# A change to a kernel

A Trainium2 kernel in raw Bass. Each change is traced through the code before it is run; then its result is given, and at the end why.

## The inputs

From the reference program:

~~~python
D_MODEL = 1024
BATCH = 1
SEQ = 512
DEPTH = 2
CONF_WIDTH = D_MODEL // 4
CONF_KERNEL = 31
SC_WIDTH = D_MODEL // 4
SC_KERNEL = 3
ATTN_WIDTH = D_MODEL // 2
ATTN_HEADS = 4
V_HEAD_DIM = ATTN_WIDTH // ATTN_HEADS
QK_HEAD_DIM = V_HEAD_DIM // 2
D_MIX = CONF_WIDTH + SC_WIDTH + ATTN_WIDTH
QK_WIDTH = ATTN_HEADS * 2 * QK_HEAD_DIM
IN_WIDTH = 2 * CONF_WIDTH + 3 * SC_WIDTH + 2 * QK_WIDTH + ATTN_WIDTH
D_FF = -(-8 * D_MODEL // (3 * 256)) * 256
ROPE_THETA = 10000.0
Q_BLOCK = 128
EPS = 1e-6
kernel_name = "hybrid_conformer_shortconv_diffattn_encoder"
_drawn_inputs = setup_inputs
def setup_inputs(seed: int = 0) -> dict:
    key = jax.random.key(seed)
    ks = jax.random.split(key, 24)
    f32 = jnp.float32
    nrm = lambda k, shape, s: jax.random.normal(k, shape, f32) * s
    gain = lambda k, shape: 1.0 + 0.02 * jax.random.normal(k, shape, f32)
    L, D = DEPTH, D_MODEL
    return {
        "x": nrm(ks[0], (BATCH, SEQ, D), 1.0),
        "c": nrm(ks[1], (BATCH, D), 1.0),
        "positions": jnp.arange(SEQ, dtype=jnp.int32),
        "norm1_g": gain(ks[2], (L, D)),
        "norm2_g": gain(ks[3], (L, D)),
        "w_ada": nrm(ks[4], (L, D, 6 * D), D ** -0.5),
        "b_ada": nrm(ks[5], (L, 6 * D), 0.02),
        "w_in": nrm(ks[6], (L, D, IN_WIDTH), D ** -0.5),
        "conv_a_w": nrm(ks[7], (L, CONF_KERNEL, CONF_WIDTH), CONF_KERNEL ** -0.5),
        "conv_a_b": nrm(ks[8], (L, CONF_WIDTH), 0.02),
        "conv_a_norm_g": gain(ks[9], (L, CONF_WIDTH)),
        "conv_b_w": nrm(ks[10], (L, SC_KERNEL, SC_WIDTH), SC_KERNEL ** -0.5),
        "sc_norm_g": gain(ks[11], (L, SC_WIDTH)),
        "q_norm_g": gain(ks[12], (L, QK_HEAD_DIM)),
        "k_norm_g": gain(ks[13], (L, QK_HEAD_DIM)),
        "lam_q1": nrm(ks[14], (L, QK_HEAD_DIM), 0.1),
        "lam_k1": nrm(ks[15], (L, QK_HEAD_DIM), 0.1),
        "lam_q2": nrm(ks[16], (L, QK_HEAD_DIM), 0.1),
        "lam_k2": nrm(ks[17], (L, QK_HEAD_DIM), 0.1),
        "attn_norm_g": gain(ks[18], (L, V_HEAD_DIM)),
        "w_out": nrm(ks[19], (L, D_MIX, D), D_MIX ** -0.5),
        "w_gate_up": nrm(ks[20], (L, D, 2 * D_FF), D ** -0.5),
        "w_down": nrm(ks[21], (L, D_FF, D), D_FF ** -0.5),
    }
def setup_inputs(seed=0):
    import zlib
    import numpy as np
    out = dict(_drawn_inputs(seed))
    spreads = {}
    factors = {'norm1_g': 3.996,
     'norm2_g': 3.196,
     'conv_a_b': 8.0,
     'conv_a_norm_g': 8.0,
     'sc_norm_g': 6.792,
     'q_norm_g': 8.0,
     'k_norm_g': 8.0,
     'lam_q1': 3.444,
     'lam_k1': 4.079,
     'lam_q2': 3.376,
     'lam_k2': 4.519,
     'attn_norm_g': 6.126}
    for name, (base, spread) in spreads.items():
        noise = np.random.default_rng([zlib.crc32(name.encode()), seed]).standard_normal(out[name].shape)
        drawn = base * np.exp(spread * noise) if base else spread * noise
        out[name] = __import__('jax').numpy.asarray(drawn.astype(out[name].dtype))
    for name, factor in factors.items():
        out[name] = (out[name] * factor).astype(out[name].dtype)
    return out
~~~

## The kernel

This version passes the check below. Parts that the changes do not touch are left out, as marked.

~~~python
from contextlib import ExitStack
import numpy as np
import concourse.bass as bass
from concourse import mybir
F32 = mybir.dt.float32
F32R = mybir.dt.float32r
I32 = mybir.dt.int32
ALU = mybir.AluOpType
ACT = mybir.ActivationFunctionType
AX_X = mybir.AxisListType.X
P = 128
D = 1024
T = 512
L = 2
KC = D // P
# ... lines 16 to 20 left out
PAD_A = TAPS_A // 2
PAD_B = TAPS_B // 2
HEADS = 4
# ... lines 24 to 27 left out
FF = 2816
FC = FF // P
EPS = 1e-6
ROPE_THETA = 10000.0
UE = 1024
RING = 4
RAW = 2
N_AK, N_Q, N_V, N_B, N_OUT, N_GU = 8, 4, 4, 6, 8, 2 * FC
# ... lines 36 to 40 left out
U_B = U_V + N_V
U_OUT = U_B + N_B
U_GU = U_OUT + N_OUT
U_DOWN = U_GU + N_GU
N_LATE = 2
# ... lines 46 to 52 stand in the diff
COMB_Y, COMB_Z, COMB_X, COMB_V = range(4)
SUM_1, SUM_3, SUM_2, SUM_4 = range(4)
SUM_OF = {1: SUM_3, 2: SUM_2, 4: SUM_1, 6: SUM_4}
ALONE = {0: 1, 1: 2, 2: 3, 4: 4, 5: 5}
OWN_LO = {0: 1, 1: 2, 2: 3, 4: 4, 6: 5}
UNITS = U_DOWN + N_DOWN
A_AT = ((0, 2, 4, 6), (0, 1, 2, 3))
K_AT = ((1, 3, 5, 7), (4, 5, 6, 7))
DMA_FIRST, DMA_END = U_V, U_OUT + RING
DMA_MORE = (U_GU, U_GU + RING)
# ... lines 63 to 78 left out
GU_MOD_STEPS = 7
# ... lines 80 to 82 left out
C_GA = C_BA + CC
C_WB = C_GA + CC
C_GB = C_WB + CC * TAPS_B
# ... lines 86 to 89 left out
PROBS = 3
# ... lines 91 to 93 left out
TAP_SLOTS = 6
# ... lines 95 to 130 left out
def twelve_bit_parts(value, n):
    parts, rest = [], float(value)
    for _ in range(n):
        exp = np.floor(np.log2(abs(rest)))
        step = 2.0 ** (exp - 11)
# ... lines 136 to 139 left out
def encoder_kernel(nc, x_in, c_in, pos_in, freq_in, pcol_in, rows_in, ada_in, w_in, out):
    ctx = ExitStack()
    with ctx:
        top = [nc.sbuf_base]
        def place(name, shape, dt=F32, at=None):
            size = 4 * int(np.prod(shape[1:]))
            size += -size % 32
            if at is None:
                at = top[0]
                top[0] += size
            return nc.alloc_sbuf_tensor_at(name, shape, dt, offset=at), at + size
        def sb(name, shape, dt=F32):
            return place(name, shape, dt)[0]
# ... lines 153 to 158 stand in the diff
        h_lo_base = top[0]
        h_lo = sb("h_lo", [P, KC, T], F32R)
        gu_base = top[0]
        gu_hi = sb("gu_hi", [P, FC, T], F32R)
        gu_lo = sb("gu_lo", [P, FC, T], F32R)
        raw = sb("raw", [P, RAW, UE])
        w_hi = sb("w_hi", [P, RING, UE], F32R)
        w_lo = sb("w_lo", [P, RING, UE], F32R)
        rstd_base = top[0]
        rstd = sb("rstd", [P, 2, T])
        wa = sb("work_a", [P, 2, T])
        wb = sb("work_b", [P, 2, T])
        sq_base = top[0]
        sq_sum = sb("sq_sum", [P, T])
        cb_base = top[0]
# ... lines 174 to 202 left out
        at = gu_base
        ua, at = place("ua", [P, CC, T + 2 * PAD_A], at=at)
        uc, at = place("uc", [P, CC, T], at=at)
        hb, at = place("hb", [P, CC, T + 2 * PAD_B], at=at)
        yb, at = place("yb", [P, CC, T], at=at)
        rope_base = at
        tn, at = place("tn", [P, 2, T], at=at)
        tb, at = place("tb", [P, 2, T], at=at)
        ta, at = place("ta", [P, 2, T], at=at)
        prob, _ = place("prob", [P, PROBS, 2, T], at=rope_base)
        qk_base = at
        qk, at = place("qk", [P, 2, NT, T], at=at)
        w_t = [place(f"w_t{i}", [P, NT, T], at=qk_base + 4 * NT * T * i)[0] for i in range(2)]
        v, at = place("v", [P, NT, T], at=at)
        qt_base = at
        q_t, at = place("q_t", [P, HEADS, T], at=at)
        k_t, at = place("k_t", [P, HEADS, T], at=at)
        q_r, _ = place("q_t_hi", [P, HEADS, T], F32R, at=qt_base)
        k_r, _ = place("k_t_hi", [P, HEADS, T], F32R, at=qt_base + 4 * HEADS * T)
        oc0, _ = place("oc0", [P, T], at=sq_base)
        oc1, at = place("oc1", [P, T], at=at)
# ... lines 224 to 226 left out
        c_row, _ = place("c_row", [1, D], at=spare_base)
        tap_sum, tap_end = place("tap_sum", [P, CC, T], at=spare_base)
        tap_product, tap_end = place("tap_product", [P, TAP_SLOTS, T], at=tap_end)
        assert tap_end <= at
        q_lo, k_lo_at = place("q_t_lo", [P, HEADS, T], F32R, at=spare_base)
        k_lo, _ = place("k_t_lo", [P, HEADS, T], F32R, at=k_lo_at)
        lam_prod, at = place("lam_prod", [P, 2 * L, DQ], at=at)
        assert at <= gu_end, "the mixer's buffers fit gu"
        xg_lo, at = place("xg_lo", [P, KC, T], F32R, at=gu_base + 8 * T)
        xg_hi, at = place("xg_hi", [P, KC, T], F32R, at=at)
        late_w, at = place("late_w", [P, N_LATE, UE], at=at)
# ... lines 238 to 252 stand in the diff
        turns, at = place("turns", [P, NT, HALF, len(TERMS)], at=rope_base)
        whole, at = place("whole_turns", [P, NT, HALF, len(TERMS)], at=at)
        ang, at = place("ang", [P, 5, NT, HALF], at=at)
        ang_hi, at = place("ang_hi", [P, NT, HALF], F32R, at=at)
        assert at <= qk_base
        first_ring, at = place("ada_ring_first", [P, 8, D], at=qk_base)
        assert at <= qt_base + 4 * HEADS * T
        mid_a, _ = place("ada_ring_mid_a", [P, 4, D], at=spare_base)
        mid_b, _ = place("ada_ring_mid_b", [P, 4, D], at=qt_base)
        gu_ring, at = place("ada_ring_gu", [P, 4, D], at=gu_end - 4 * 4 * D)
        assert at <= gu_end and 4 * 4 * D == 4 * T * (FC - 2 * GU_MOD_STEPS)
        late_ring, at = place("ada_ring_late", [P, 4, D], at=h_lo_base)
        assert at <= gu_base
# ... lines 266 to 273 left out
        ps = ctx.enter_context(nc.psum_tensor("ps", [P, 8, T], F32))
# ... lines 275 to 397 left out
        s_sg = sem("ff_silu")
        s_pr = sem("ff_product")
        s_ghi = sem("gu_hi_ready")
        s_gu = sem("gu_ready")
# ... lines 402 to 405 left out
        s_ws = sem("weight_sum")
        s_qhi = sem("weight_part_hi")
        s_wqlo = sem("weight_part_lo")
        s_qp = sem("part_product")
        s_seed = sem("first_product_copied")
        s_p5 = sem("fifth_product_copied")
        s_pw = sem("common_sum_copied")
        s_gadd = sem("gate_half_summed")
# ... lines 414 to 419 stand in the diff
            else:
                before = m // 8 if m < M_GU else M_GU // 8 + (m - M_DOWN) // 8
                eng.wait_ge(s_ada[m % 8 if m < M_GU else (m - M_DOWN) % 8], 16 * (before + 1))
        def chunks_before(k):
# ... lines 424 to 426 left out
        U_S = UNITS * (L - 1) + U_GU + 2 * S_FIRST
        def part_slot(w, q, k):
            s = (7 * q + k) % (2 * RING)
            return w[:, s // 2, s % 2 * S_COL:(s % 2 + 1) * S_COL]
        def part_raw(q):
            buffers = (raw[:, 0], raw[:, 1], raw_third[:])
# ... lines 433 to 440 stand in the diff
            else:
                eng.wait_ge(s_unit, U_S + 2 * q + (1 if k == 3 else 2))
        block = ctx.enter_context(nc.Block())
        @block.sync
        def _(sp):
# ... lines 446 to 448 left out
            for i in range(KC // 2):
                sp.dma_start(xT[:, 2 * i:2 * i + 2, :], x_in[:, 2 * i:2 * i + 2, :]).then_inc(s_x[i], 16)
# ... lines 451 to 455 left out
            begin = RAW
            for l in range(L):
                end = UNITS * l + DMA_FIRST
# ... lines 459 to 464 left out
                begin = (UNITS * l + DMA_END if l else DMA_MORE[1]) + RAW
# ... lines 466 to 488 left out
            for n in range(KC):
                sp.wait_ge(s_xnew, 2 * KC * (L - 1) + KC + n + 1)
                sp.dma_start(out[n], xT[:, n, :]).then_inc(s_store, 16)
            sp.wait_ge(s_store, 16 * KC)
        @block.gpsimd
        def _(pool):
# ... lines 495 to 582 left out
            pool.dma_start(late_w[:, 0, :], w_in[U_GU]).then_inc(s_latew, 16)
# ... lines 584 to 602 left out
            for u in range(UNITS + U_V, UNITS + U_B + RING):
                add_raw(u)
            attention(1)
            add_raw(UNITS + DMA_END - 1)
            for q in range(S_PAIRS):
# ... lines 608 to 613 stand in the diff
                act.activation(w_lo[:, u % RING, :], raw[:, u % RAW, :], ACT.Copy, scale=-1.0).then_inc(s_nhi, 1)
            def split_hi(u, i=0, per=0, neg=True):
                unit_raw_wait(act, u, i, per)
                act.activation(w_hi[:, u % RING, :], raw[:, u % RAW, :], ACT.Copy).then_inc(s_whi, 1)
                if lo_by_dma(u) and neg:
                    split_neg(u)
            def step(u, i=0, per=0, split=True, neg=True):
                act.wait_ge(s_unit, u + 1 + per * i)
                if split:
                    split_hi(u + RING, i, per, neg)
            def square_x(n, k):
# ... lines 625 to 627 left out
                act.activation(wa[:, k % 2, :], xT[:, k, :], ACT.Square).then_inc(s_sq, 1)
            def square_halves(n):
# ... lines 630 to 632 left out
                act.activation(wa[:, 1, a], xT[:, KC - 1, a], ACT.Square).then_inc(s_sqhalf, 1)
                act.wait_ge(s_xnew, KC * n)
                act.activation(wa[:, 1, b], xT[:, KC - 1, b], ACT.Square).then_inc(s_sq, 1)
# ... lines 636 to 652 left out
            def conv_x_gain_hi(k):
                act.wait_ge(s_xnew, KC + k + 1)
                act.activation(h_hi[:, k, :], xT[:, k, :], ACT.Copy, scale=gain[:, 1, 0, k:k + 1]).then_inc(s_yghi, 1)
# ... lines 656 to 659 left out
            def scale_late(l, j):
                u = UNITS * l + U_GU + j
                for k in range(KC):
                    a = mod_at(SH2, k)
                    src = raw[:, u % RAW, k * P:(k + 1) * P] if l else late_w[:, j, k * P:(k + 1) * P]
# ... lines 665 to 679 left out
            def norm_hi(l, which, k):
# ... lines 681 to 685 left out
                act.activation(h_hi[:, k, :], wb[:, k % 2, :], ACT.Identity,
                               bias=mod[:, l, a:a + 1]).then_inc(s_hhi, 1)
            def norm_full(l, k):
                a = mod_at(SH2, k)
                act.activation(h_full[:, k, :], wb[:, k % 2, :], ACT.Identity,
                               bias=mod[:, l, a:a + 1]).then_inc(s_hf, 1)
            def part_hi(q, k):
                u = U_S + 2 * q
                if q and k:
                    part_done(act, q - 1, k - 1)
                elif q > 1:
                    part_done(act, q - 2, 6)
                if k in (0, 5):
                    unit_raw_wait(act, u + 1, 0, 0)
                elif k == 3:
                    unit_raw_wait(act, u, 0, 0)
                else:
                    act.wait_ge(s_ws, 4 * q + SUM_OF[k] + 1)
                hi = act.activation(part_slot(w_hi, q, k), part_source(q, k), ACT.Copy)
                if k in OWN_LO:
                    hi.then_inc(s_qhi, 1)
                else:
                    hi.then_inc(s_whi, 1)
            def gu_high(l, f):
                act.wait_ge(s_pr, FC * l + f + 1)
                act.activation(gu_hi[:, f, :], wb[:, f % 2, :], ACT.Copy).then_inc(s_ghi, 1)
            def gu_negative(f):
                act.activation(gu_lo[:, f, :], wb[:, f % 2, :], ACT.Copy, scale=-1.0).then_inc(s_gneg, 1)
            def first_parts(l):
                for k in range(4):
                    act.wait_ge(s_comb, k + 1)
                    act.activation(comb_hi[:, k], comb[:, k], ACT.Copy).then_inc(s_chi, 1)
                for j in range(4):
                    f = S_FIRST - 2 + j // 2
                    act.wait_ge(s_unit, U_S - 4 + j + 1)
                    if j % 2 == 0:
                        act.activation(wa[:, f % 2, :], ps[:, j, :], ACT.Silu).then_inc(s_sg, 1)
# ... lines 723 to 727 left out
            def seven_products(l, q):
                f = S_FIRST + q
                last = q == S_PAIRS - 1
# ... lines 731 to 734 left out
                act.activation(ps[:, B_2, 0:S_TOK], ps[:, bank, 0:S_TOK], ACT.Copy).then_inc(s_seed, 1)
# ... lines 736 to 740 left out
                act.activation(part_5[:], ps[:, B_5, 0:S_TOK], ACT.Copy).then_inc(s_p5, 1)
# ... lines 742 to 745 left out
                act.activation(part_w[:], ps[:, bank, 0:S_TOK], ACT.Copy).then_inc(s_pw, 1)
# ... lines 747 to 755 left out
                act.activation(wa[:, f % 2, :], wa[:, f % 2, :], ACT.Silu).then_inc(s_sg, 1)
# ... lines 757 to 784 left out
            def copy_v(l, t):
# ... lines 786 to 789 left out
                act.activation(v[:, t, :], ps[:, B_KV[t], :], ACT.Copy).then_inc(s_v, 1)
            def copy_k_t(l, h):
                act.wait_ge(s_ktr, HEADS * l + h + 1)
                act.activation((k_r if l else k_t)[:, h, :], ps[:, h, :], ACT.Copy).then_inc(s_kt, 1)
            def copy_q_t(l, h):
                act.wait_ge(s_qtr, HEADS * l + h + 1)
                act.activation((q_r if l else q_t)[:, h, :], ps[:, h, :], ACT.Copy).then_inc(s_qt, 1)
# ... lines 797 to 805 left out
            def scale_p0(l, it):
# ... lines 807 to 810 left out
                act.activation(p0, p0, ACT.Copy, scale=row_inv[:, it, 0:1]).then_inc(s_p0, 1)
            def copy_w_t(l, it):
# ... lines 813 to 816 left out
                act.activation(w_t[h % 2][:, :, qt * P:(qt + 1) * P],
                               ps[:, B_W, :].rearrange("p (k q) -> p k q", k=NT), ACT.Copy).then_inc(s_wt, 1)
            def copy_o(l, h):
# ... lines 820 to 822 left out
                act.activation(oc[h % 2][:], ps[:, B_O, :], ACT.Copy).then_inc(s_oc, 1)
# ... lines 824 to 841 left out
            def conv_silu(l, k):
                act.wait_ge(s_mt, KC * l + chunks_before(k + 1))
                for c in range(CC):
                    act.activation(uc[:, c, :], uc[:, c, :], ACT.Silu).then_inc(s_silu, 1)
            def y_hi(l, k):
                for z in stat_chunks(STATS[k]):
                    if z < CC:
                        act.wait_ge(s_silu, CC * l + z + 1)
                        src = uc[:, z, :]
                    else:
                        act.wait_ge(s_mt, KC * l + SCALED.index(z) + 1)
                        src = yb[:, z - CC, :] if z < 2 * CC else oc[z % 2][:]
                    act.activation(h_hi[:, z, :], src, ACT.Copy).then_inc(s_yhi, 1)
            def tap_products(first, end):
                for r in range(first, end):
                    n, c = divmod(r, CC)
                    j = TAPS_A - SCALAR_TAPS + n
                    if n == 0:
                        act.wait_ge(s_ua, CC)
                        act.wait_ge(s_pad, 4)
                        dst = tap_sum[:, c, :]
                    else:
                        dst = tap_product[:, (r - CC) % TAP_SLOTS, :]
# ... lines 865 to 869 left out
            act.activation(c_b[:].rearrange("p (b t) -> p b t", b=2), ps[:, 0:2, :], ACT.Silu).then_inc(s_cact, 1)
            for k in range(KC):
                act.wait_ge(s_x[k // 2], 16)
                act.activation(sq0[:, k, :], xT[:, k, :], ACT.Square).then_inc(s_sq, 1)
# ... lines 874 to 880 left out
            for l in range(L):
                U = UNITS * l
# ... lines 883 to 944 left out
                def beside_tile(it):
                    if it in COPY_AT:
                        c = COPY_AT.index(it)
                        act.wait_ge(s_unit, U + U_B + 2 * c + 1)
                        act.activation(yb[:, c, :], ps[:, B_B[0], :], ACT.Copy).then_inc(s_cg, 1)
# ... lines 950 to 992 left out
                late = l == L - 1
# ... lines 994 to 1004 left out
                if late:
                    norm_rstd(2 * l + 1)
                    act.wait_ge(s_lps, LATE_BEFORE[l] + N_LATE)
                    act.activation(late_bias[:], ps[:, B_LATE, 0:N_LATE * P:P], ACT.Copy).then_inc(s_lb, 1)
# ... lines 1009 to 1024 left out
                for j in range(4):
                    step(U + U_GU + j)
                    f = j // 2
                    if j == 2:
                        act.activation(wa[:, f, :], ps[:, j, :], ACT.Silu).then_inc(s_sg, 1)
                    elif j == 0:
                        if l == 0:
                            act.wait_ge(s_lps, 1)
                            act.activation(late_bias[:, 0:1], ps[:, B_LATE, 0:1], ACT.Copy).then_inc(s_lb, 1)
                        act.wait_ge(s_lb, l + 1)
                        act.wait_ge(s_late, LATE_BEFORE[l] + j + 1)
                        act.activation(wa[:, f, :], wa[:, f, :], ACT.Silu,
                                       bias=late_bias[:, j:j + 1]).then_inc(s_sg, 1)
                    else:
                        act.wait_ge(s_pr, FC * l + f + 1)
                        act.activation(gu_hi[:, f, :], wb[:, f, :], ACT.Copy).then_inc(s_ghi, 1)
                if late:
# ... lines 1042 to 1056 stand in the diff
                    for j in range(3):
                        if last or 3 * n + j < N_DOWN - 1:
                            step(U + U_DOWN + 3 * n + j, split=not last or 3 * n + j < N_DOWN - RING)
                    if not last:
                        square_x(2 * l + 2, n)
# ... lines 1062 to 1064 left out
                if not last:
                    step(U + UNITS - 1)
                    norm_rstd(2 * l + 2)
                    act.wait_ge(s_cbps, 2 * CC)
                    act.activation(conv_bias[:], ps[:, B_CONV, 0:2 * CC * P:P], ACT.Copy).then_inc(s_cb, 1)
        @block.vector
        def _(dve):
            def split_lo(u, i=0, per=0):
# ... lines 1073 to 1075 left out
                dve.tensor_tensor(w_lo[:, u % RING, :], raw[:, u % RAW, :], w_hi[:, u % RING, :].bitcast(F32),
                                  ALU.subtract).then_inc(s_wlo, 1)
# ... lines 1078 to 1083 left out
            def angle_turns():
# ... lines 1085 to 1092 left out
                for i, (a, p) in enumerate(TERMS):
                    src = ang[:, 1] if a else ang_hi[:].bitcast(F32)
# ... lines 1095 to 1133 left out
            def norm_lo(l, which, k):
# ... lines 1135 to 1137 left out
                dve.scalar_tensor_tensor(h_lo[:, k, :], wb[:, k % 2, :], mod[:, l, a:a + 1],
                                         h_hi[:, k, :].bitcast(F32), ALU.add, ALU.subtract).then_inc(s_h, 1)
# ... lines 1140 to 1148 left out
            def conv_x_gain_lo(k):
                dve.wait_ge(s_yghi, k + 1)
                dve.scalar_tensor_tensor(h_lo[:, k, :], xT[:, k, :], gain[:, 1, 0, k:k + 1],
                                         h_hi[:, k, :].bitcast(F32), ALU.mult, ALU.subtract).then_inc(s_yglo, 1)
# ... lines 1153 to 1166 left out
            def x_gain_lo(l, k):
                dve.wait_ge(s_xghi, KC * l + k + 1)
                dve.scalar_tensor_tensor(xg_lo[:, k, :], xT[:, k, :], gain[:, l, 1, k:k + 1],
                                         xg_hi[:, k, :].bitcast(F32), ALU.mult, ALU.subtract).then_inc(s_xglo, 1)
# ... lines 1171 to 1192 left out
            def conv_input(l):
                if l:
                    dve.wait_ge(s_unit, UNITS * l + CC * 2)
                    for c in range(2 * CC):
                        dst = uc[:, c, :] if c < CC else ua[:, c - CC, PAD_A:PAD_A + T]
# ... lines 1198 to 1333 left out
            def mix_scale(l, k):
                m = STATS[k]
                dve.wait_ge(s_mrs, 6 * l + k + 1)
                for z in stat_chunks(m):
                    if z < CC:
                        src, dst, g = uc[:, z, :], uc[:, z, :], pcol[:, l, C_GA + z:C_GA + z + 1]
                    elif z < 2 * CC:
                        src, dst, g = yb[:, z - CC, :], yb[:, z - CC, :], pcol[:, l, C_GB + z - CC:C_GB + z - CC + 1]
                    else:
                        src, dst, g = head_source(z - 2 * CC), oc[z % 2][:], g_out[:, l:l + 1]
                    dve.scalar_tensor_tensor(dst, src, g, rstd[:, k % 2, :], ALU.mult, ALU.mult).then_inc(s_mt, 1)
            def y_lo(l, k):
                for z in stat_chunks(STATS[k]):
                    src = uc[:, z, :] if z < CC else yb[:, z - CC, :] if z < 2 * CC else oc[z % 2][:]
                    dve.wait_ge(s_yhi, KC * l + CHUNKS.index(z) + 1)
                    dve.tensor_tensor(h_lo[:, z, :], src, h_hi[:, z, :].bitcast(F32), ALU.subtract).then_inc(s_y, 1)
            def norm_sum(n, k):
# ... lines 1351 to 1353 left out
                else:
                    dve.wait_ge(s_sum, sums_before(n) + k)
                    dve.tensor_tensor(sq_sum[:], sq_sum[:], wa[:, k % 2, :], ALU.add).then_inc(s_sum, 1)
            def add_to_x(l, n, bank, g, unit):
                dve.wait_ge(s_unit, unit)
# ... lines 1359 to 1361 left out
            def add_halves(l, bank, g, unit):
                dve.wait_ge(s_unit, unit)
# ... lines 1364 to 1380 left out
            for l in range(L):
                U = UNITS * l
# ... lines 1383 to 1402 left out
                for s in range(first, U_B):
# ... lines 1404 to 1444 left out
                    if l == 0 and s == U_V + 2:
                        dve.wait_ge(s_lame, 1)
                        for m in range(L):
                            lam_init = 0.8 - 0.6 * float(np.exp(-0.3 * m))
                            dve.scalar_tensor_tensor(neg_lam[:, m:m + 1], lam[:, m, 3:4], -lam_init, lam[:, m, 2:3],
                                                     ALU.add, ALU.subtract).then_inc(s_lam, 1)
# ... lines 1451 to 1523 left out
                for s in range(N_OUT):
# ... lines 1525 to 1534 left out
                    if l:
# ... lines 1536 to 1538 left out
                        late = RING <= s < RING + N_LATE
# ... lines 1540 to 1556 left out
                if l == 0:
                    norm(l, 1)
                    split_lo(U + U_GU + RING - 1)
                    late_shift(l, 0)
                    dve.wait_ge(s_unit, U + U_GU + 1)
                    dve.tensor_tensor(wa[:, 0, :], ps[:, 0, :], rstd[:, 0, :], ALU.mult).then_inc(s_late, 1)
                else:
                    norm(l, 1, U + U_GU + RING - 1, halves=False)
                def swiglu_step(i, first, first_mod=None):
                    for j in range(4):
                        f = j // 2
                        if first_mod is not None:
# ... lines 1569 to 1575 stand in the diff
                        split_lo(U + U_GU + j + RING, i, 4)
                        if j % 2:
                            dve.wait_ge(s_ghi, FC * l + f + 1 + 2 * i)
                            dve.tensor_tensor(gu_lo[:, 2 * i + f, :], wb[:, f, :],
                                              gu_hi[:, 2 * i + f, :].bitcast(F32), ALU.subtract).then_inc(s_gu, 1)
                def part_lo(q, k):
# ... lines 1582 to 1587 left out
                    lo = dve.tensor_tensor(part_slot(w_lo, q, k), part_source(q, k), part_slot(w_hi, q, k).bitcast(F32),
                                           ALU.subtract)
# ... lines 1590 to 1593 left out
                def weight_sum(q, i):
                    u = U_S + 2 * q
                    gate, up = part_raw(q)
                    one, two = slice(0, S_COL), slice(S_COL, UE)
                    if i == SUM_1:
                        unit_raw_wait(dve, u, 0, 0)
                        x, y, op = gate[:, one], gate[:, two], ALU.add
                    elif i == SUM_3:
                        unit_raw_wait(dve, u + 1, 0, 0)
# ... lines 1603 to 1613 stand in the diff
                    c, d = h_full[:, 0:n, two], h_full[:, n:KC, two]
                    dve.wait_ge(s_hf, KC)
                    if i == COMB_Z:
                        dve.wait_ge(s_comb, COMB_Y + 1)
                    elif i == COMB_V:
                        dve.wait_ge(s_comb, COMB_Z + 1)
                    x, y = ((c, d), (a, comb[:, COMB_Y]), (c, a), (b, comb[:, COMB_Z]))[i]
                    dve.tensor_tensor(comb[:, i], x, y, ALU.subtract).then_inc(s_comb, 1)
                def combination_lo(i):
                    dve.wait_ge(s_chi, i + 1)
                    dve.tensor_tensor(comb_lo[:, i], comb[:, i], comb_hi[:, i].bitcast(F32),
                                      ALU.subtract).then_inc(s_clo, 1)
                def gu_low(f):
                    dve.wait_ge(s_ghi, FC * l + f + 1)
                    dve.tensor_tensor(gu_lo[:, f, :], wb[:, f % 2, :], gu_hi[:, f, :].bitcast(F32),
                                      ALU.subtract).then_inc(s_gu, 1)
                def first_parts():
# ... lines 1631 to 1637 left out
                    for j in (1, 3):
                        f = S_FIRST - 2 + j // 2
                        dve.wait_ge(s_unit, U_S - 4 + j + 1)
                        dve.wait_ge(s_sg, FC * l + f + 1)
                        dve.tensor_tensor(wb[:, f % 2, :], ps[:, j, :], wa[:, f % 2, :], ALU.mult).then_inc(s_pr, 1)
# ... lines 1643 to 1661 left out
                def first_half_product(q):
                    f = S_FIRST + q
                    part_done(dve, q, 5)
                    dve.wait_ge(s_sg, FC * l + f + 1)
                    if q > 1:
                        dve.wait_ge(s_gulo[q % 2], 16 * (q // 2))
                    dve.tensor_tensor(wb[:, f % 2, 0:S_TOK], ps[:, B_2, 0:S_TOK], wa[:, f % 2, 0:S_TOK], ALU.mult)
                def second_half_product(q):
                    f = S_FIRST + q
                    part_done(dve, q, 6)
                    dve.tensor_tensor(wb[:, f % 2, S_TOK:T], ps[:, B_G[q % 2], 0:S_TOK], wa[:, f % 2, S_TOK:T],
                                      ALU.mult).then_inc(s_pr, 1)
                def seven_products(q):
                    last = q == S_PAIRS - 1
# ... lines 1676 to 1699 left out
                def late_ends():
                    dve.wait_ge(s_h, KC * (2 * l + 2))
                    dve.wait_ge(s_hf, KC)
                    for j, dst in enumerate((wa[:, 0, :], wb[:, 0, :])):
                        dve.wait_ge(s_unit, U + U_GU + j + 1)
                        dve.tensor_tensor(dst, ps[:, j, :], rstd[:, 0, :], ALU.mult).then_inc(s_late, 1)
                    split_lo(U + U_GU + RING)
                    for j in range(4):
                        f = j // 2
                        if j % 2:
                            dve.wait_ge(s_sg, FC * l + f + 1)
                        if j == 1:
                            dve.wait_ge(s_lb, l + 1)
                            dve.wait_ge(s_late, LATE_BEFORE[l] + 2)
                            dve.scalar_tensor_tensor(wb[:, f, :], wb[:, f, :], late_bias[:, 1:2], wa[:, f, :], ALU.add,
                                                     ALU.mult).then_inc(s_pr, 1)
                        elif j == 3:
                            dve.wait_ge(s_unit, U + U_GU + j + 1)
                            dve.tensor_tensor(wb[:, f, :], ps[:, j, :], wa[:, f, :], ALU.mult).then_inc(s_pr, 1)
                        if j == 3:
                            token_combination(COMB_X)
                        if j:
                            split_lo(U + U_GU + j + RING)
                        if j % 2:
                            dve.wait_ge(s_ghi, FC * l + f + 1)
                            dve.tensor_tensor(gu_lo[:, f, :], wb[:, f, :], gu_hi[:, f, :].bitcast(F32),
                                              ALU.subtract).then_inc(s_gu, 1)
# ... lines 1727 to 1747 stand in the diff
                last = l == L - 1
                if not last:
                    mod_finish(1, 0, 2 * KC)
                    dve.wait_ge(s_mod, MODS)
                    make_gain(1, 0)
                dots_left = list(range(M_DOWN, L * MODS))
                for n in range(KC):
# ... lines 1755 to 1760 stand in the diff
                                conv_shift(u + RING - U - UNITS)
                            split_lo(u + RING)
                        if not last:
                            for m in dots_left[:2]:
# ... lines 1765 to 1781 left out
        def _(pe):
# ... lines 1783 to 1787 left out
            def product(dst, w, b, rhs, n, start, stop):
                whi, wlo = w_hi[:, w, b * P:(b + 1) * P], w_lo[:, w, b * P:(b + 1) * P]
                pe.matmul(dst, whi, rhs[0][:, n, :], start=start, stop=False)
                pe.matmul(dst, wlo, rhs[0][:, n, :], start=False, stop=False)
                return pe.matmul(dst, whi, rhs[1][:, n, :], start=False, stop=stop)
            def warm_up(n):
                for _ in range(n):
                    pe.matmul(ps[:, 2, 0:P], ones[:], ones[:], start=True, stop=True)
            h, gu = (h_hi, h_lo), (gu_hi, gu_lo)
            order = list(range(KC))
            def unit(u, bank, rhs, order, i=0, per=0, start=True, stop=True):
                weights_split(u, i, per)
                for b, n in enumerate(order):
                    mm = product(ps[:, bank, :], u % RING, b, rhs, n, start and b == 0,
                                 stop and b == len(order) - 1)
                mm.then_inc(s_unit, 1)
# ... lines 1804 to 1810 stand in the diff
                for k, (bank, rhs) in enumerate(plan):
                    start, stop = k in (0, 1), k in (3, 5, 6)
                    if k in OWN_LO:
                        pe.wait_ge(s_wqlo, len(OWN_LO) * q + OWN_LO[k])
                    else:
                        pe.wait_ge(s_wlo, lo_by_vector(U_S + 2 * q + (0 if k == 3 else 1)))
                    if q == 0 and 1 <= k <= 4:
                        pe.wait_ge(s_clo, {1: COMB_Y, 2: COMB_Z, 3: COMB_V, 4: COMB_X}[k] + 1)
                    if k == 0:
                        pe.wait_ge(s_pr, FC * (L - 1) + S_FIRST + q - 1)
# ... lines 1821 to 1831 left out
                    for b in range(n):
                        cols = slice(b * P, (b + 1) * P)
                        dst = ps[:, bank, 0:S_TOK]
# ... lines 1835 to 1840 left out
            def units_by_chunk(us, banks, order, hi_sem, lo_sem, base, part=range(KC), rhs=(h_hi, h_lo)):
# ... lines 1842 to 1890 left out
            def norm_stat(n):
# ... lines 1892 to 1894 left out
                for b, c, squared, count, done in zip(B_HALF_STAT, HALVES, (s_sqhalf, s_sq), (n, KC * (n + 1)),
                                                      (s_sthalf, s_nstat)):
                    pe.wait_ge(squared, count)
                    pe.matmul(ps[:, b, c], ones[:], wa[:, 1, c], start=False, stop=True).then_inc(done, 1)
# ... lines 1899 to 1942 left out
            for l in range(L):
                U = UNITS * l
# ... lines 1945 to 2127 left out
                late = [U + U_GU + j for j in range(LATE_UNITS[l])]
# ... lines 2129 to 2134 left out
                units_by_chunk(late, range(N_LATE), order, s_xghi, s_xglo, KC * l, range(2, KC), xg)
                rest = range(LATE_UNITS[l], LATE_UNITS[l] + 2)
                units_by_chunk([U + U_GU + j for j in rest], rest, order, s_hhi, s_h, KC * (2 * l + 1))
                if l == 0:
                    units_by_chunk([U + U_GU + 3], [3], order, s_hhi, s_h, KC, range(0, KC // 2))
                    late_sums(l)
                    units_by_chunk([U + U_GU + 3], [3], order, s_hhi, s_h, KC, range(KC // 2, KC))
                if l:
                    for j in range(4):
                        pe.wait_ge(s_pr if j % 2 else s_sg, FC * l + j // 2 + 1)
# ... lines 2145 to 2157 stand in the diff
                            pe.wait_ge(s_gu, FC * l + f + nb - by_dma)
                            if l:
                                for p in range(2):
                                    pe.wait_ge(s_gulo[p], 16 * ((by_dma + 1 - p) // 2))
                            unit(U + U_DOWN + 3 * c + j, B_DOWN + c % 2, gu, range(f, f + nb), i, 12,
# ... lines 2163 to 2167 left out
def _stream(w_in, w_out, w_gate_up, w_down):
    s = np.zeros((L, UNITS, P, UE), np.float32)
# ... lines 2170 to 2196 left out
def kernel(**inputs):
# ... lines 2198 to 2200 left out
    order = _mod_order()
# ... lines 2202 to 2228 left out
~~~

## The check

Each version is built for the chip and then run in the instruction-level simulator with its race detector on. The run must end, and the outputs must be finite and agree with the reference within bounds. A version can fail by a data race, a semaphore race, a deadlock, NaN or inf, wrong values, a read of memory that it has not written, or a refusal by the build. The simulator fills memory that was never written with NaN and refuses most reads of bytes that still belong to an earlier tile.

## Change 1, to the kernel above

~~~diff
--- before.py
+++ after.py
@@ -46,7 +46,9 @@
 LATE_UNITS, LATE_BEFORE = (1, N_LATE), (0, 1)
 M_GAIN = 4 * KC
 LATE_SUMS = 3
-S_FIRST, S_END = 4, 14
+S_FIRST, S_END = 4, 22
+S_COMB = 14
+Q_HOME, Q_BANKS, Q_SPILL, Q_MOVE = 8, 2, 0, 3
 S_PAIRS = S_END - S_FIRST
 S_COL = UE // 2
 S_TOK = T // 2
@@ -153,6 +155,7 @@
         def sem(name):
             return ctx.enter_context(nc.semaphore(name))
         top[0] += -top[0] % 32
+        x_base = top[0]
         xT = sb("xT", [P, KC, T])
         h_base = top[0]
         h_hi = sb("h_hi", [P, KC, T], F32R)
@@ -238,15 +241,18 @@
         assert at <= gu_base + 4 * T * FC
         gu_lo_base = gu_base + 4 * T * FC
         h_full, at = place("h_full", [P, KC, T], at=gu_lo_base + 4 * T * S_FIRST)
-        assert at <= gu_lo_base + 4 * T * S_END
-        comb_hi, at = place("comb_hi", [P, 4, KC // 2, S_TOK], F32R, at=gu_base + 4 * T * S_END)
+        assert at <= gu_lo_base + 4 * T * S_COMB
+        comb_hi, at = place("comb_hi", [P, 4, KC // 2, S_TOK], F32R, at=gu_base + 4 * T * S_COMB)
         assert at <= gu_lo_base
-        comb, _ = place("comb", [P, 4, KC // 2, S_TOK], at=gu_lo_base + 4 * T * S_END)
-        comb_lo, at = place("comb_lo", [P, 4, KC // 2, S_TOK], F32R, at=gu_lo_base + 4 * T * S_END)
+        comb, _ = place("comb", [P, 4, KC // 2, S_TOK], at=gu_lo_base + 4 * T * S_COMB)
+        comb_lo, at = place("comb_lo", [P, 4, KC // 2, S_TOK], F32R, at=gu_lo_base + 4 * T * S_COMB)
         assert at <= gu_end
         raw_third, _ = place("raw_third", [P, UE], at=rstd_base)
         w_sum, at = place("weight_sums", [P, 4, S_COL], at=cb_base)
         assert at == cb_base + 4 * (D + 4 * NT * DQ)
+        home_x, _ = place("comb_home_x", [P, 2, 2, KC // 2, S_TOK], F32R, at=x_base)
+        home_cb, end = place("comb_home_cb", [P, 2, KC // 2, S_TOK], F32R, at=cb_base)
+        assert end <= at
         part_w, part_5 = (place(name, [P, S_TOK], at=sq_base + 4 * S_TOK * i)[0]
                           for i, name in enumerate(("part_w", "part_5")))
         sq0, _ = place("sq_first", [P, KC, T], at=h_lo_base)
@@ -414,6 +420,9 @@
         s_gneg = sem("gu_negated")
         s_gulo = [sem(f"gu_lo_added{i}") for i in range(2)]
         s_store = sem("stored")
+        s_spill = sem("x_spilled")
+        s_home = sem("comb_home_landed")
+        s_back = [sem(f"x_back{i}") for i in range(KC)]
         def ada_landed(eng, m):
             if M_GU <= m < M_DOWN:
                 eng.wait_ge(s_ada_gu[m % 4], 16 * ((m - M_GU) // 4 + 1))
@@ -433,8 +442,16 @@
             return buffers[2 * q % 3], buffers[(2 * q + 1) % 3]
         def part_source(q, k):
             gate, up = part_raw(q)
-            return (up[:, 0:S_COL], w_sum[:, SUM_3], w_sum[:, SUM_2], gate[:, S_COL:UE], w_sum[:, SUM_1],
-                    up[:, S_COL:UE], w_sum[:, SUM_4])[k]
+            return (up[:, 0:S_COL], part_sum(q, SUM_3), part_sum(q, SUM_2), gate[:, S_COL:UE], part_sum(q, SUM_1),
+                    up[:, S_COL:UE], part_sum(q, SUM_4))[k]
+        def part_sum(q, i):
+            return w_sum[:, i] if q < Q_BANKS else ps[:, i, :]
+        def comb_home(i):
+            if i == COMB_V:
+                return h_hi[:, 0:KC // 2, S_TOK:T], h_lo[:, 0:KC // 2, S_TOK:T]
+            if i == COMB_X:
+                return home_cb[:, 0], home_cb[:, 1]
+            return home_x[:, i, 0], home_x[:, i, 1]
         def part_done(eng, q, k):
             if k in ALONE:
                 eng.wait_ge(s_qp, len(ALONE) * q + ALONE[k])
@@ -608,6 +625,18 @@
                 f = S_FIRST + q
                 pool.wait_ge(s_gneg, q + 1)
                 pool.dma_start(gu_lo[:, f, :], wb[:, f % 2, :], accum_op=ALU.add).then_inc(s_gulo[q % 2], 16)
+                if q == Q_SPILL:
+                    for n in range(KC):
+                        pool.dma_start(out[n], xT[:, n, :]).then_inc(s_spill, 16)
+                if q == Q_MOVE:
+                    part_done(pool, Q_BANKS - 1, 6)
+                    pool.wait_ge(s_spill, 16 * KC)
+                    for i in range(4):
+                        for src, dst in zip((comb_hi[:, i], comb_lo[:, i]), comb_home(i)):
+                            pool.dma_start(dst, src).then_inc(s_home, 16)
+            part_done(pool, S_PAIRS - 1, 6)
+            for n in range(KC):
+                pool.dma_start(xT[:, n, :], out[n]).then_inc(s_back[n], 16)
         @block.scalar
         def _(act):
             def split_neg(u):
@@ -1042,15 +1071,16 @@
                     first_parts(l)
                     for q in range(S_PAIRS):
                         seven_products(l, q)
-                with act.Fori(S_END // 2 if late else 1, N_GU // 4) as i:
-                    for j in range(4):
-                        step(U + U_GU + j, i, 4)
-                        f = j // 2
-                        if j % 2 == 0:
-                            act.activation(wa[:, f, :], ps[:, j, :], ACT.Silu).then_inc(s_sg, 1)
-                        else:
-                            act.wait_ge(s_pr, FC * l + f + 1 + 2 * i)
-                            act.activation(gu_hi[:, 2 * i + f, :], wb[:, f, :], ACT.Copy).then_inc(s_ghi, 1)
+                if not late:
+                    with act.Fori(1, N_GU // 4) as i:
+                        for j in range(4):
+                            step(U + U_GU + j, i, 4)
+                            f = j // 2
+                            if j % 2 == 0:
+                                act.activation(wa[:, f, :], ps[:, j, :], ACT.Silu).then_inc(s_sg, 1)
+                            else:
+                                act.wait_ge(s_pr, FC * l + f + 1 + 2 * i)
+                                act.activation(gu_hi[:, 2 * i + f, :], wb[:, f, :], ACT.Copy).then_inc(s_ghi, 1)
                 act.preload_act_table_set("natural_log_exp_and_others")
                 last = l == L - 1
                 for n in range(KC):
@@ -1569,7 +1599,7 @@
                             mod_dot(first_mod + j)
                         if j % 2:
                             if not first:
-                                dve.wait_ge(s_gu, FC * l + f - 1 - S_PAIRS * l + 2 * i)
+                                dve.wait_ge(s_gu, FC * l + f - 1 + 2 * i)
                             dve.wait_ge(s_unit, U + U_GU + j + 1 + 4 * i)
                             dve.wait_ge(s_sg, FC * l + f + 1 + 2 * i)
                             dve.tensor_tensor(wb[:, f, :], ps[:, j, :], wa[:, f, :], ALU.mult).then_inc(s_pr, 1)
@@ -1603,11 +1633,11 @@
                         x, y, op = gate[:, one], up[:, one], ALU.subtract
                     elif i == SUM_2:
                         dve.wait_ge(s_ws, 4 * q + SUM_1 + 1)
-                        x, y, op = w_sum[:, SUM_1], up[:, one], ALU.subtract
+                        x, y, op = part_sum(q, SUM_1), up[:, one], ALU.subtract
                     else:
                         dve.wait_ge(s_ws, 4 * q + SUM_2 + 1)
-                        x, y, op = up[:, two], w_sum[:, SUM_2], ALU.subtract
-                    dve.tensor_tensor(w_sum[:, i], x, y, op).then_inc(s_ws, 1)
+                        x, y, op = up[:, two], part_sum(q, SUM_2), ALU.subtract
+                    dve.tensor_tensor(part_sum(q, i), x, y, op).then_inc(s_ws, 1)
                 def token_combination(i):
                     one, two, n = slice(0, S_TOK), slice(S_TOK, T), KC // 2
                     a, b = h_full[:, 0:n, one], h_full[:, n:KC, one]
@@ -1727,21 +1757,16 @@
                         if j == 1:
                             token_combination(COMB_Y)
                             token_combination(COMB_Z)
-                begin = 1
                 if l == 0:
-                    begin = GU_MOD_STEPS
                     for i in range(GU_MOD_STEPS):
                         swiglu_step(i, i == 0, M_GU + 4 * i)
+                    with dve.Fori(GU_MOD_STEPS, N_GU // 4) as i:
+                        swiglu_step(i, False)
                 else:
-                    begin = S_END // 2
                     late_ends()
                     first_parts()
                     for q in range(S_PAIRS):
                         seven_products(q)
-                    for i in range(2):
-                        dve.wait_ge(s_gulo[i], 16 * (S_PAIRS // 2))
-                with dve.Fori(begin, N_GU // 4) as i:
-                    swiglu_step(i, False)
                 if l == 0:
                     mod_finish(0, mod_at(G2, 0), KC)
                     dve.wait_ge(s_mod, MODS - 2 * KC)
@@ -1755,6 +1780,8 @@
                     for j in range(3):
                         u = U + U_DOWN + 3 * n + j
                         if j == 2:
+                            if last:
+                                dve.wait_ge(s_back[n], 16)
                             add_to_x(l, n, B_DOWN + n % 2, G2, u + 1)
                         if 3 * n + j < N_DOWN - (RING if last else 1):
                             if not last and u + RING >= U + UNITS:
@@ -1804,7 +1831,9 @@
             def seven_products(q):
                 one, two, n = slice(0, S_TOK), slice(S_TOK, T), KC // 2
                 quarter = lambda k, c: tuple(t[:, k * n:(k + 1) * n, c] for t in (h_hi, h_lo))
-                combined = lambda i: (comb_hi[:, i], comb_lo[:, i])
+                combined = lambda i: (comb_hi[:, i], comb_lo[:, i]) if q < Q_HOME else comb_home(i)
+                if q == Q_HOME:
+                    pe.wait_ge(s_home, 16 * 8)
                 g = B_G[q % 2]
                 plan = ((g, quarter(0, one)), (B_5, combined(COMB_Y)), (g, combined(COMB_Z)), (B_5, combined(COMB_V)),
                         (g, combined(COMB_X)), (B_2, quarter(1, one)), (g, quarter(1, two)))
@@ -2145,13 +2174,17 @@
                         unit(U + U_GU + 4 + j, j, h, order)
                     for q in range(S_PAIRS):
                         seven_products(q)
-                with pe.Fori(S_END // 2 if l else 1, N_GU // 4) as i:
-                    for j in range(4):
-                        pe.wait_ge(s_pr if j % 2 else s_sg, FC * l + j // 2 - 1 + 2 * i)
-                        unit(U + U_GU + j, j, h, order, i, 4)
+                    pe.wait_ge(s_pr, FC * l + S_END - 1)
+                else:
+                    with pe.Fori(1, N_GU // 4) as i:
+                        for j in range(4):
+                            pe.wait_ge(s_pr if j % 2 else s_sg, FC * l + j // 2 - 1 + 2 * i)
+                            unit(U + U_GU + j, j, h, order, i, 4)
                 with pe.Fori(0, 2) as i:
                     for c in range(4):
                         pe.wait_ge(s_xnew, KC * (2 * l + 1) + c - 1 + 4 * i)
+                        if l and c == 1:
+                            pe.wait_ge(s_pr, FC * l + S_END)
                         f = 0
                         for j, nb in enumerate(DOWN_BLOCKS):
                             by_dma = l * (min(f + nb, S_END) - S_FIRST)
~~~

### Trace

1. The hunks in order.
 - Constants: `S_END` 14 to 22, so `S_PAIRS` goes from 10 to 18. `S_COMB=14`, `Q_HOME=8`, `Q_BANKS=2`, `Q_SPILL=0` and `Q_MOVE=3` are new.
 - Placement: `x_base`; `comb*` pinned at slot 14; `home_x` over `xT`; `home_cb` at `cb_base`.
 - Semaphores: `s_spill`, `s_home` and eight `s_back`.
 - `part_sum`: SBUF `w_sum` for q<2, PSUM banks 0-3 after. `comb_home` names the new copies.
 - Pool: spill `xT` to `out`, move `comb`, restore `xT`.
 - ACT, DVE, PE: the layer-1 loop over the remaining gate/up steps goes; `s_gu` arithmetic is simplified; `s_back` and `s_pr` waits are added.

2. Space. `comb_hi` is 4·4·256·4 = 16384 bytes, eight slots of 2048. From slot 14 it ends at slot 22 = FC, so `at <= gu_lo_base` holds with equality. `h_full` covers `gu_lo` slots 4 to 12, below 14. `home_x` is 2·2·4·256·4 = 16384 bytes, exactly `xT` (8·512·4). `home_cb` is 8192 bytes, exactly `w_sum`, so `end <= at` holds.

3. Does the spill save the right `xT`? Pool issues `pool.dma_start(out[n], xT[:, n, :])` after `s_gneg` ≥ 1. That lies behind the f=4 product, and so behind the layer-1 `h` values formed from a finished `xT`. The move waits `s_spill` at 16·8 = 128, the full total of eight DMAs, before writing `home_x`. The Trainium skill's DMA page says only the completion count orders a dependent DMA, and the full count is used. Closed.

4. Are the move's destinations dead? `part_done(pool, Q_BANKS - 1, 6)` means PE finished pair 1, part 6. `w_sum` is used only for q=0 and 1, and each summed part's ACT and DVE reads precede its matmul. Part 6 uses SUM_4, the last sum, so `home_cb` is free. COMB_V goes to `h_hi/h_lo[:, 0:4, 256:512]`. The plan uses `quarter(0, one)`, `quarter(1, one)` and `quarter(1, two)`; quarter (0, two) is unused, and the ordinary units that read it precede pair 0 on PE. Closed.

5. Do the sources survive the move? `gu_hi[:, 14]` and `gu_lo[:, 14]` are first written for q=10, after `s_pr` for f=14. That follows PE's pair 10, and PE waited `s_home` ≥ 128 at q=8. Eight DMAs of 16 give exactly 128. Pairs 0-7 read the old copies on PE earlier in its order. Closed by `pe.wait_ge(s_home, 16 * 8)`.

6. Are the move DMAs legal? They are F32R to F32R from Pool. The DMA page ties casts, including a float32r destination, to the GpSimd queue, which issues them. Shapes are [128,4,256] on both sides.

7. The restore. Pool waits `part_done(S_PAIRS - 1, 6)`, so PE has finished reading every `comb_home`. `out` was already complete. DVE waits `s_back[n]` ≥ 16 before `add_to_x`, and SP stores `out[n]` only after the corresponding `s_xnew`, so the restore's read of `out[n]` precedes the final write. Each semaphore has one increment set.

8. PSUM operands. SUM_2 reads `part_sum(q, SUM_1)` and SBUF `up`; SUM_4 reads SBUF `up` and `part_sum(q, SUM_2)`; `part_lo` reads one PSUM source and SBUF `w_hi`. Each has at most one PSUM tensor input, and 512 fp32 fill one bank. ACT reads PSUM legally. Banks 0-3 were last used by `first_parts`: DVE's products wait `s_sg`, so ACT's reads there finish before the pair-2 sums on DVE.

9. Could ACT and DVE meet in one bank? For q≥2, `part_hi(q,2)` waits `s_ws` ≥ 4q+3 and reads bank 2, while SUM_4 waits the same count and also reads bank 2. The Trainium skill's PSUM page warns that two engines reading one bank and quadrant collide. DVE's interleaving of `weight_sum` and `part_lo` (1676-1699) is left out. ACT's k=2 also waits for PE's pair q-1, part 1, so a sum made ahead may already be complete. Printed lines neither order the pair nor establish an overlap; this remains open. Reuse of a bank by the next pair is WAR against the hi and lo reads, the same relation as the single `w_sum` buffer.

10. Does the ring join the down units? Parts number 7·18 = 126, and 126 mod 8 = 6; formerly 70 mod 8 = 6. Units advance from U_GU+28 to U_GU+44, both the same mod 4. The raw phase changes: pair 17 uses buffers 34%3=1 and 35%3=2, formerly 0 and 1. The next unit goes to raw[0], last held by unit 33; unit 37 to raw[1], held by 34. Waiting on the unit two back would be late, not early. The SP loading lines are left out.

11. The removed DVE wait on `s_gulo`. DOWN's last block has by_dma = 18: PE waits 16·(19//2)=144 and 16·(18//2)=144, nine DMAs per parity. Earlier blocks wait less; can later increments satisfy those? `first_half_product` waits 16·(q//2) before reusing `wb`; q=16 needs 128, so only one DMA per parity is in flight. `s_gu` reaches 22+4=26 and the wait is 22+4. Closed.

12. PE waits `s_pr` ≥ 43 before DOWN and 44 at c=1; pair 17 supplies the forty-fourth without needing DOWN. No cycle appears. Pool's `part_done` wait at q=3 concerns pair 1, already behind. The layer-0 `swiglu_step` wait is unchanged since l=0.

13. Forecast. No certain fault appears. The riskiest access is the shared read of PSUM bank 2 in step 9; next is the changed raw phase in step 10. The riskiest new overwrite, `home_x` on `xT`, closes with `pool.wait_ge(s_spill, 16 * KC)`. A pass is the more likely result, with a bank conflict the main alternative.

Verdict before the run: it passes the check (chance of passing: 66 in 100).

### Result

The version failed with a data race.

~~~text
PsumBankConflict: PSUM bank conflict (core 0): Activation READ(ps) and the earlier DVE READ(ps) both use PSUM bank 2, partitions 0-31, and nothing orders them: the earlier instruction is DVE instruction #879 and engine Activation is only synchronized with DVE instructions through #878.
Prior Instruction I-4681 : DVE TensorTensor wait:S[weight_sum]>=11 out=[dt.float32@ps_set+1536:[[4096, 128], [1, 512]]] in=[dt.float32@raw_third_119_set+512:[[1024, 128], [1, 512]], dt.float32@ps_set+1024:[[4096, 128], [1, 512]]] op=AluOpType.subtract  update:S[weight_sum]++1
Current Instruction I-2225 : ACT Activation wait:S[weight_sum]>=11 out=[dt.float32r@w_hi_55_set:[[4096, 128], [1, 512]]] in=[dt.float32@ps_set+1024:[[4096, 128], [1, 512]], 0, 1, 0] func=ActivationFunctionType.Copy  update:S[weight_part_hi]++1
~~~

## Trying a fix

Step 9 left this open. For q=2, DVE's `SUM_4` and ACT's `part_hi(2, 2)` both wait `weight_sum` at 11, then read bank 2. ACT knows DVE only through #878, and #879 is `SUM_4`. The repair must order ACT's read behind that sum.

~~~diff
--- before.py
+++ after.py
@@ -730,5 +730,5 @@
                     unit_raw_wait(act, u, 0, 0)
                 else:
-                    act.wait_ge(s_ws, 4 * q + SUM_OF[k] + 1)
+                    act.wait_ge(s_ws, 4 * q + (SUM_4 if k == 2 and q >= Q_BANKS else SUM_OF[k]) + 1)
                 hi = act.activation(part_slot(w_hi, q, k), part_source(q, k), ACT.Copy)
                 if k in OWN_LO:
~~~

For q=2 the wait becomes 12, which only `SUM_4` supplies, so bank 2 passes from DVE to ACT. Bank 0 stays ordered because `part_hi` for k=4 likely follows k=2 on ACT. A deadlock would need DVE to wait, ahead of `SUM_4`, for ACT's `part_hi(q, 2)` or for ACT's work behind it, as `part_lo(q, 2)` does; the neighbouring numbers #878 and #879 speak against that. The changed raw phase of step 10 and left-out lines remain the main risks, so a pass is likely. Chance of passing: 82 in 100.

The patched version passed the check.

The run confirms the order that the patch adds; the patched version was not run on a chip. The patch cures the fault: for q = 2 and later, ACT's copy of part 2 begins after `SUM_4` has read the bank. Part 4's wait is unchanged. That it follows part 2 on ACT was, as the forecast's "likely" says, a guess at left-out lines.

## Why change 1 failed

One value of a semaphore that releases two readers does not order them. The Trainium skill's PSUM page gives the rule that decides the case: two engines on one bank and quadrant collide even when both read.

For q below `Q_BANKS`, and in the kernel before the change, the sums lie in `w_sum` in SBUF, where that rule does not apply.

The PSUM page measured ScalarE reads against VectorE reads raising `PSUM_COLLISION` with mostly wrong data, so an overlap would be a fault on a chip as well.

The trace in hindsight. Step 9 found the exact pair, then left it open: "Printed lines neither order the pair nor establish an overlap". No overlap needs to be established; accesses by two engines to one bank and quadrant that nothing orders are enough for the checker. That a sum "made ahead may already be complete" would be an order only if DVE issued this `SUM_4` before work that PE's pair q-1, part 1 waited for, and the message shows no such order.

Step 9 also passed over the same shape in bank 0: `SUM_2` reads `SUM_1` after the count 4q + 1, which is also the count that part 4 on ACT waits for. ACT's order of parts is not printed. The patched version leaves that wait as it was and passes, so the run showed no race there.

Step 13's "No certain fault appears" follows from step 9's mistake. Step 10's raw phase, the second doubt, is left as it was in the patched version, which passes.

To carry over. When a buffer moves from SBUF to PSUM, list every pair of engines that touch the same bank and quadrant, reads included. Two consumers on different engines released by the same semaphore value are unordered unless another wait puts one after the other's completion.
